# A change to a kernel

A Trainium2 kernel in Tile. Each change is traced through the code before it is run; then its result is given, and at the end why.

## The inputs

From the reference program:

~~~python
D_MODEL = 1024
BATCH = 1
SEQ = 512
DEPTH = 1
CTX_LEN = 256
GRID_W = 64
ROPE_BASE = 10000.0
NORM_EPS = 1e-6
DA_HEADS = 4
DA_QK_DIM = 64
DA_V_DIM = 2 * DA_QK_DIM
DA_WIDTH = DA_HEADS * DA_V_DIM
Q_BLOCK = 128
GLA_HEADS = 4
GLA_K_DIM = 64
GLA_V_DIM = 128
GLA_WIDTH = GLA_HEADS * GLA_V_DIM
GLA_GATE_RANK = 16
GLA_GATE_TAU = 16.0
GLA_CHUNK = 64
MIX_WIDTH = DA_WIDTH + GLA_WIDTH
IN_PROJ_SIZES = (DA_HEADS * 2 * DA_QK_DIM, DA_HEADS * 2 * DA_QK_DIM, DA_WIDTH,
                 GLA_HEADS * GLA_K_DIM, GLA_HEADS * GLA_K_DIM, GLA_WIDTH, GLA_WIDTH,
                 GLA_GATE_RANK, GLA_GATE_RANK)
IN_PROJ_DIM = sum(IN_PROJ_SIZES)
N_GROUPS = 4
EXPERTS_PER_GROUP = 8
N_EXPERTS = N_GROUPS * EXPERTS_PER_GROUP
TOP_K = 2
EXPERT_HIDDEN = 512
DISPATCH_BLOCK = 128
DEPTH_2 = 2
D_FF = 2816
FFN_RES_SCALE = 0.5
A_HEADS = 8
A_HEAD_DIM = 64
A_PATTERNS = ((128, 1), (512, 4), (2048, 16))
A_BLOCK = 128
B_HEADS = 4
B_HEAD_DIM = 128
B_CONV = 4
B_CHUNK = 64
C_GROUPS = 4
def setup_inputs(seed=0):
    out = dict(first_inputs(seed))
    for name, value in second_inputs(seed + 1).items():
        if name != "x":
            out[name + "_2"] = value
    return out
def setup_inputs(seed=0):
    import zlib
    import numpy as np
    out = dict(_drawn_inputs(seed))
    spreads = {}
    factors = {'norm_mix_g': 3.892,
     'da_lambda': 6.947,
     'da_subln_g': 36.155,
     'gla_gate_b': 3.247,
     'gla_norm_g': 8.0,
     'router_group_b': 44.168,
     'router_expert_b': 29.824,
     'odd_conv_b_2': 3.826,
     'odd_d_skip_2': 9.578,
     'norm_ffn_g': 8.0}
    for name, (base, spread) in spreads.items():
        noise = np.random.default_rng([zlib.crc32(name.encode()), seed]).standard_normal(out[name].shape)
        drawn = base * np.exp(spread * noise) if base else spread * noise
        out[name] = jnp.asarray(drawn.astype(out[name].dtype))
    for name, factor in factors.items():
        out[name] = (out[name] * factor).astype(out[name].dtype)
    return out
~~~

## The kernel

This version passes the check below. Parts that the changes do not touch are left out, as marked.

~~~python
from contextlib import ExitStack
import concourse.bass as bass
import concourse.tile as tile
from concourse import mybir
F32 = mybir.dt.float32
F32R = mybir.dt.float32r
I32 = mybir.dt.int32
AF = mybir.ActivationFunctionType
OP = mybir.AluOpType
AX = mybir.AxisListType
PSUM = bass.MemoryType.PSUM
EPS = 1e-6
D = 1024
KD = D // 128
# ... lines 15 to 17 left out
def const_array():
# ... lines 19 to 21 left out
    same = (p // 64) == (f // 64)
    parts = {"ident": p == f, "ones": np.ones((128, 128)), "bones": same, "bup": same & (p <= f),
             "blo": same & (p >= f), "up": p <= f, "sup": p < f}
    parts["iota8"] = np.arange(8)[None, :] - 8.0 + 0 * p
    parts["iota32"] = np.arange(32)[None, :] + 0.0 * p
    parts["slotcol"] = np.arange(16)[None, :] * 128.0 + p + 1
    parts["iota256"] = np.arange(256)[None, :] + 1.0 + 0 * p
    parts["neg"] = np.where(p > f, -1e30, 0.0)
    for s in range(6):
        b = 1 << s
        parts[f"lev{s}"] = (p // (2 * b) == f // (2 * b)) & (p // b % 2 == 0) & (f // b % 2 == 1)
    d = p + 384 - np.arange(512)[None, :]
    c = ((d >= 0) & (d <= 128)).astype(np.float64) + ((d >= 0) & (d % 4 == 0)) + ((d >= 0) & (d % 16 == 0))
    parts["lnc"] = 8 * np.where(c > 0, np.log(np.maximum(c, 1)), -1e30)
    arrs, n = [], 0
    for k, v in parts.items():
# ... lines 38 to 42 left out
    live = [[0, n, g] for g, n in streams]
# ... lines 44 to 56 left out
class Env:
# ... lines 58 to 63 left out
        at = (self.nc.sbuf_base + 31) // 32 * 32
# ... lines 65 to 77 left out
        self.held = {}
        self.low = heap
        self.zone = 16
        self.tmp = ctx.enter_context(tc.tile_pool(name="tmp", bufs=3))
        self.ps = ctx.enter_context(tc.tile_pool(name="ps", bufs=1, space=PSUM))
# ... lines 83 to 114 left out
    def g(self, name, dt=F32, n=1, brief=False):
# ... lines 116 to 119 left out
        for i in range(lo, hi - n + 1):
            if all(i + k in self.free_at for k in range(n)):
# ... lines 122 to 125 left out
                if best is None or age < best[0]:
                    best = (age, i)
        if best is None and brief and lo:
            return self.g(name, dt, n)
        assert best is not None, (name, n, sorted(self.free_at), [(v[1], v[3]) for v in self.held.values()])
# ... lines 131 to 135 left out
        self.held[id(ap)] = (ap, i, n, name)
        return ap
    def free(self, *aps):
        self.clock += 1
        for ap in aps:
            _, i, n, _ = self.held.pop(id(ap))
            for k in range(n):
                self.free_at[i + k] = self.clock
    def small(self, shape, name, dt=F32, bufs=2):
        return self.tmp.tile(shape, dt, name=name, bufs=bufs)
# ... lines 146 to 174 left out
    def bank(self, which="mm"):
        s = self.sets[which]
        s.append(s.pop(0))
        return self.ps.tile([128, 512], F32, tag=f"b{s[-1]}", name="bank", bufs=1)
    def aux(self):
        return self.bank("aux")
# ... lines 181 to 186 left out
    def lend(self, n, after=0):
# ... lines 188 to 193 left out
    def used_w(self, *views):
        for v in views:
            for i, (w, ap) in enumerate(self.lent):
                if w is v:
# ... lines 198 to 200 left out
    def load_w(self, src, kt, w, ring=None):
# ... lines 202 to 211 left out
        if ap is not None:
# ... lines 213 to 234 left out
        at.raw, at.split = v, split
# ... lines 236 to 298 left out
    def sum_squares(self, src, junk, parts=1):
        nc = self.nc
        ss = self.small([128, parts], "n_ss", bufs=4)
        w = src.shape[1] // parts
        for c in range(parts):
# ... lines 304 to 313 left out
    def norm_rows(self, src, gain=None, ss=None, xn=None):
        nc = self.nc
        if ss is None:
# ... lines 317 to 319 left out
        if gain is None:
# ... lines 321 to 380 left out
    at = E.load_split(w[:, c0:c0 + 256], KD, 256)
    for m in range(2):
        bank = E.bank()
# ... lines 384 to 387 left out
    at = E.load_split(w[:, c0:c0 + 128], KD, 128)
    bank = E.bank()
# ... lines 390 to 392 left out
    at = E.load_split(w[:, c0:c0 + 256], KD, 256, pw=256)
    for i in range(NT // 2):
        bank = E.bank()
# ... lines 396 to 400 left out
def conv4(E, bank, col, bias=0.0):
    nc = E.nc
    cv, th = E.g("cv"), E.g("th")
    nc.scalar.activation(cv, bank, AF.Identity, scale=col(3), bias=bias)
# ... lines 405 to 411 left out
    E.nc.scalar.activation(out, x, AF.Tanh, scale=0.5)
    E.nc.vector.scalar_tensor_tensor(out, out, 1.0, x, op0=OP.add, op1=OP.mult)
# ... lines 414 to 420 left out
def proj_32(E, bank, at, xh, xl):
    for k in range(KD):
        for x in (xh, xl):
            E.nc.tensor.matmul(bank[:64], at(k), x[:, k, :], start=k == 0 and x is xh, stop=k == KD - 1 and x is xl)
def proj_halves(E, jobs, xh, xl):
    for a, b in ((0, 256), (256, 512)):
        (at, banks), rest = jobs[0], jobs[1:]
        proj_32(E, banks[0][:, a:b], at, xh[:, :, a:b], xl[:, :, a:b])
        for at, banks in rest:
# ... lines 430 to 432 left out
class Ffn:
    def __init__(self, E, wg, wu, wd):
        self.E, self.wg, self.wu, self.wd = E, wg, wu, wd
# ... lines 436 to 439 left out
    def product(self, pg, pu, acts, view):
        E, nc = self.E, self.E.nc
        s = E.g("f_silu")
        nc.scalar.activation(s, pg, AF.Silu)
        nc.vector.tensor_tensor(s, s, pu, op=OP.mult)
# ... lines 445 to 447 left out
    def start(self, xh, xl):
        E = self.E
        acts = [[E.g("ah", F32R, 2), E.g("al", F32R, 2)] for m in range(2)]
        ws = [self.first, None]
        for a, b in ((0, 256), (256, 512)):
            banks = [[E.bank() if a == 0 else E.aux() for w in range(2)] for m in range(2)]
            for cc in range(2):
                if ws[cc] is None:
# ... lines 456 to 466 left out
        E, nc = self.E, self.E.nc
# ... lines 468 to 521 left out
class Even:
    def __init__(self, E, a):
        self.E, self.w, self.wout = E, a["even_w_in"], a["even_w_out"]
        self.a = a
    def preload(self):
        E = self.E
        self.first = [E.load_32(self.w[:, 3592 - 128:3592], pool=True), E.load_split(self.w[:, 2048:2304], KD, 256, pool=True)]
    def scalars(self, bank):
        E, nc, a = self.E, self.E.nc, self.a
# ... lines 531 to 565 left out
    def qkv(self, j, names, out):
        for nm in names:
            i0 = {"q": 0, "k": 4, "v": 8}[nm] + 2 * j
            yield from proj_T(self.E, self.w, 1536 + i0 * 128, self.xh, self.xl,
                              lambda m, bank: self.conv(nm, j, m, bank, out))
    def conv(self, nm, j, m, bank, out):
        cw = self.a["even_conv_cols"]
        i = {"q": 0, "k": 4, "v": 8}[nm] + 2 * j + m
        out[nm, m] = conv4(self.E, bank, lambda k: cw[:, k * 12 + i:k * 12 + i + 1])
    def start(self):
        E = self.E
# ... lines 577 to 587 left out
        E, nc = self.E, self.E.nc
# ... lines 589 to 597 left out
    def prep(self, h, q, k, v):
        E, nc = self.E, self.E.nc
        st = {}
        aux = lambda: E.bank(f"B{h % 2}")
# ... lines 602 to 609 left out
        pg = aux()
        for t in range(NT):
            nc.tensor.matmul(blk(pg, t), self.g[:, t, h:h + 1].to_broadcast([128, 128]), E.c("bup"),
                             start=True, stop=True)
        dt, qd = E.g("dt"), E.g("qd")
        for t in range(NT):
            nc.vector.tensor_scalar(blk(dt, t), blk(pg, t), self.gc[:, t, h:h + 1], 0.0, op0=OP.subtract, op1=OP.min)
        nc.scalar.activation(qd, pg, AF.Exp)
# ... lines 618 to 692 left out
        pu, pw = aux(), aux()
        for t in range(NT):
            nc.tensor.matmul(blk(pu, t), blk(y, t), blk(vb, t), start=True, stop=True)
# ... lines 696 to 698 left out
        nc.scalar.copy(vb, pu)
# ... lines 700 to 704 left out
        E, nc = self.E, self.E.nc
# ... lines 706 to 749 left out
        E, nc = self.E, self.E.nc
# ... lines 751 to 758 left out
    def finish(self, j):
        E, nc = self.E, self.E.nc
        sts, o, zg = self.pair(j), self.od, self.zg
# ... lines 762 to 792 left out
        E, nc = self.E, self.E.nc
# ... lines 794 to 805 left out
        E, nc = self.E, self.E.nc
# ... lines 807 to 851 left out
    def run(self, x, y, done, preload, before_out):
        E = self.E
# ... lines 854 to 857 left out
        E.nc.gpsimd.tensor_scalar(self.hw, self.hw, 0.5, None, op0=OP.mult)
        out = self.start()
        E.banks(mm=(0, 1), S=(0, 1), T=(2, 3, 4), B=(5, 6, 7), B0=(2, 3, 4), B1=(5, 6, 7))
# ... lines 861 to 864 left out
        nxt = {}
        weave((self.scan(self.pair(0)), 8), (chain(self.qkv(1, "kvq", nxt), self.gate(0)), 8))
        weave((self.finish(0), 2), (prep(2, nxt), 12), (prep(3, nxt), 12), (chain(self.gate(1), self.attn_proj(1)), 8))
        E.free(*x)
        weave((self.scan(self.pair(1)), 8), (self.attention(0), 24))
        E.banks(mm=(6, 7), S=(0, 1), T=(2, 3, 4), B=(5,))
        weave((self.attention(1), 18), (self.finish(1), 3), (out_part(E, self.wout, self.o, y, (0, 4)), 4))
        E.free(rare)
        E.banks(mm=range(0, 4), aux=range(4, 8))
        before_out()
        drain(out_part(E, self.wout, self.o, y, (2, 6), preload, done))
    def pair(self, j):
        return self.st[2 * j], self.st[2 * j + 1]
def out_part(E, w, o, y, first, preload=None, done=None):
# ... lines 879 to 904 left out
class Odd:
    def __init__(self, E, a):
        self.E, self.a, self.w = E, a, a["odd_w_in"]
    def preload(self):
        E = self.E
# ... lines 910 to 912 left out
        E = self.E
# ... lines 914 to 921 left out
        E, nc, a = self.E, self.E.nc, self.a
# ... lines 923 to 979 left out
    def group_BC(self, g, bT=None, cT=None):
        E, nc = self.E, self.E.nc
        if bT is None:
# ... lines 983 to 998 left out
    def quad_in(self, q, banks=None):
        E, nc = self.E, self.E.nc
        cw, cb = self.a["odd_conv_cols"], self.a["odd_conv_bias"]
        x = [E.g("x") for i in range(2)]
        xv = [t.rearrange("p (a c) -> p a c", a=2) for t in x]
        def evac(m, bank):
# ... lines 1005 to 1009 left out
            for i2 in range(2):
                nc.scalar.copy(xv[i2][:, :, m * 128:(m + 1) * 128],
                               p[:, i2 * 256:i2 * 256 + 256].rearrange("p (a c) -> p a c", a=2))
            E.free(cv)
        if banks is None:
# ... lines 1015 to 1026 left out
        E, nc = self.E, self.E.nc
# ... lines 1028 to 1110 left out
    def group_out(self, g, y, acc, done, preload=None):
        E, nc = self.E, self.E.nc
# ... lines 1113 to 1132 left out
        nxt = normed(0)
        for t in range(NT):
            oh, ol = nxt
            if t < NT - 1:
                nxt = normed(t + 1)
# ... lines 1138 to 1152 left out
    def run(self, x, acc, done, preload, before_out):
        E = self.E
        self.xh, self.xl = (t.rearrange("p (k t) -> p k t", k=KD) for t in x)
        self.start()
        E.banks(mm=(0, 1), aux=(2, 3), Q=(4, 5, 6, 7))
# ... lines 1158 to 1165 left out
        for g in range(4):
# ... lines 1167 to 1170 left out
            nxt = [E.g("yo") for t in range(NT)]
            weave((self.quad(2 * g + 1, y), 10), (ahead(g + 1), 6))
            prev, y = y, nxt
        weave((self.quad(7, y), 10), (self.group_out(2, prev, acc, done), 4))
        E.free(self.ac, self.idr, self.scal_ap)
        E.banks(mm=range(0, 4), aux=range(4, 8))
# ... lines 1177 to 1190 left out
class Mixer1:
    def __init__(self, E, a):
        self.E, self.a, self.w = E, a, a["w_in"]
    def mod_start(self):
        E, nc, a = self.E, self.E.nc, self.a
# ... lines 1196 to 1209 left out
        E, nc = self.E, self.E.nc
        bank = E.bank("M")
# ... lines 1212 to 1231 left out
        E, nc = self.E, self.E.nc
# ... lines 1233 to 1246 left out
        self.E.nc.sync.dma_start(t, bass.AP(tensor=d.tensor, offset=d.offset, ap=[[0, 128], [1, 1024]]))
        return t
    def inputs_start(self):
        E, nc, a = self.E, self.E.nc, self.a
# ... lines 1251 to 1272 left out
        E, nc = self.E, self.E.nc
# ... lines 1274 to 1284 left out
    def proj_T(self, c0, ncol, lat, ctx, at=None):
        E = self.E
        at = at or E.load_split(self.w[:, c0:c0 + ncol], KD, ncol)
        for m in range(ncol // 128):
            ms = (m * 128, m * 128 + 128)
            if lat is not None:
# ... lines 1291 to 1294 left out
            if ctx is not None:
# ... lines 1296 to 1300 left out
        E = self.E
        at = E.load_split(self.w[:, c0:c0 + 256], KD, 256, pw=256)
# ... lines 1303 to 1313 left out
        E = self.E
# ... lines 1315 to 1320 left out
        E, nc, a = self.E, self.E.nc, self.a
# ... lines 1322 to 1331 left out
        at = E.load_32(self.w[:, 3104 - 128:3104])
# ... lines 1333 to 1346 left out
        E, nc = self.E, self.E.nc
# ... lines 1348 to 1356 left out
        E, nc = self.E, self.E.nc
# ... lines 1358 to 1382 left out
    def gla_chain(self, d, ft, o):
        E, nc = self.E, self.E.nc
        tri = E.c("bup" if d == 0 else "blo")
        gs = self.gates[d]
        aux = lambda: E.bank(f"g{ft}")
# ... lines 1388 to 1391 left out
        for part, n, t0 in ((0, LC, 0), (1, NT, LC)):
# ... lines 1393 to 1397 left out
            banks.append((p, n * 128, part))
# ... lines 1399 to 1401 left out
        for p, w, part in banks:
            nch = w // 64
            c0 = 0 if part == 0 else 4
# ... lines 1405 to 1411 left out
            src = self.kc[:, ft * L:(ft + 1) * L] if part == 0 else self.kl[ft]
            nc.gpsimd.tensor_tensor(ke[:, :w], ke[:, :w], src, op=OP.mult)
            if part == 1:
# ... lines 1415 to 1422 left out
            o0 = 0 if part == 0 else L
# ... lines 1424 to 1438 left out
    def gla_states(self, d, ft, kt, ebl, qd, sc, o, aux):
        E, nc = self.E, self.E.nc
        order = list(range(12)) if d == 0 else [3, 2, 1, 0] + list(range(11, 3, -1))
        hs = [E.g("hist", brief=True) for i in range(2)]
        at = lambda c: blk(hs[c // 4], c % 4)
# ... lines 1444 to 1446 left out
        for i in range(0, 11, 4):
# ... lines 1448 to 1457 left out
            for i2 in steps:
                c, nxt = order[i2], order[i2 + 1]
                Sn = at(nxt - 4) if nxt >= 4 else blk(gst, i2 % 3)
# ... lines 1461 to 1484 left out
        E = self.E
# ... lines 1486 to 1494 left out
        E, nc = self.E, self.E.nc
# ... lines 1496 to 1517 left out
        E, nc = self.E, self.E.nc
# ... lines 1519 to 1523 left out
        E, nc, a = self.E, self.E.nc, self.a
# ... lines 1525 to 1547 left out
        E, nc = self.E, self.E.nc
# ... lines 1549 to 1557 left out
        E, nc = self.E, self.E.nc
# ... lines 1559 to 1572 left out
    def da_start(self):
        E, nc = self.E, self.E.nc
        zero = E.g("zero")
        nc.gpsimd.memset(zero, 0.0)
        self.qm = [[E.g("qm", F32R) for part in range(2)] for m in range(2)]
# ... lines 1578 to 1583 left out
        E = self.E
# ... lines 1585 to 1589 left out
        E, nc = self.E, self.E.nc
# ... lines 1591 to 1658 left out
    def out_part(self, ops, part, gt, h):
        E, nc = self.E, self.E.nc
        w = self.a["w_out"]
        r0 = part * 512
        ch = [E.load_split(w[r0 + k * 128:r0 + (k + 2) * 128, :], 2, D, pw=512) for k in range(0, 4, 2)]
        for t in range(NT):
            tt = slice(t * 128, (t + 1) * 128)
            if part == 0:
                h.append(E.g("h", n=2))
                nc.sync.dma_start(h[t], self.a["x"][0][tt, :])
            for c in range(2):
# ... lines 1670 to 1675 left out
                (nc.vector if part and t == NT - 1 else nc.gpsimd).tensor_tensor(h[t][:, cs], h[t][:, cs], y, op=OP.add)
# ... lines 1677 to 1681 left out
        E, nc, a = self.E, self.E.nc, self.a
        E.banks(mm=range(0, 4), aux=range(4, 7), M=(7,))
# ... lines 1684 to 1697 left out
        E.banks(mm=(0, 1), S=(2, 3, 4), T=(5, 6), aux=(5, 6), M=(7,))
# ... lines 1699 to 1703 left out
        E.banks(mm=(6, 7), aux=(0, 1, 2, 3, 4, 5))
        weave((self.gla_gates(), 7), (self.gla_q(), 2))
        E.borrow(3, 0)
        E.banks(mm=(6, 7), aux=(6, 7), g0=(0, 1, 2), g1=(3, 4, 5))
# ... lines 1708 to 1716 left out
        E.banks(mm=range(0, 4), aux=range(4, 8))
# ... lines 1718 to 1730 left out
CAP = 64
class Moe:
    ONCE = 4
    def __init__(self, E, a):
        self.E, self.a = E, a
    def bcast_rows(self, name, cols):
        E, nc = self.E, self.E.nc
# ... lines 1738 to 1744 left out
        E, nc = self.E, self.E.nc
# ... lines 1746 to 1753 left out
        E, nc, a = self.E, self.E.nc, self.a
# ... lines 1755 to 1775 left out
        E, nc = self.E, self.E.nc
# ... lines 1777 to 1779 left out
        self.tmp, self.cut = E.carve("rtmp", 4)
# ... lines 1781 to 1803 left out
    def route(self, lg):
        E, nc = self.E, self.E.nc
        io4, io8, io32 = E.c("iota8")[:, 0:4], E.c("iota8"), E.c("iota32")
        sm = lambda name, n=None: self.cut([128, NT] if n is None else [128, NT, n])
# ... lines 1808 to 1827 left out
        nc.vector.tensor_reduce(m2, es, axis=AX.X, op=OP.max)
        self.first_hot(o2, es, m2, 8, io8, "8")
        w0, w1 = kp(), kp()
        nc.vector.tensor_tensor(m2, m2, m1, op=OP.subtract)
        nc.scalar.activation(m2, m2, AF.Exp)
        nc.vector.tensor_scalar(w0, m2, 1.0, None, op0=OP.add)
        nc.vector.reciprocal(w0, w0)
        nc.vector.tensor_tensor(w0, w0, gs, op=OP.mult)
        nc.vector.tensor_tensor(w1, w0, m2, op=OP.mult)
        self.ws = (w0, w1)
        sh = [128, 2 * NT, 32]
        ee = self.cut(sh)
        for i, o in enumerate((o1, o2)):
            nc.vector.tensor_tensor(ee[:, i * NT:(i + 1) * NT, :].rearrange("p t (g e) -> p t g e", g=4),
                                    og.unsqueeze(3).to_broadcast([128, NT, 4, 8]),
                                    o.unsqueeze(2).to_broadcast([128, NT, 4, 8]), op=OP.mult)
        et, run = self.cut([128, NT, 32]), self.cut([128, NT + 1, 32])
        nc.gpsimd.memset(run[:, 0, :], 0.0)
        nc.vector.tensor_tensor(et, ee[:, 0:NT, :], ee[:, NT:2 * NT, :], op=OP.add)
        for t in range(NT):
            nc.vector.tensor_tensor(run[:, t + 1, :], run[:, t, :], et[:, t, :], op=OP.add)
        flat = lambda v: v.rearrange("p t e -> p (t e)")
        p = E.aux()
        nc.tensor.matmul(p[:, 0:128], E.c("sup"), flat(et), start=True, stop=False)
        nc.tensor.matmul(p[:, 0:128], E.ones, flat(run[:, 0:NT, :]), start=False, stop=True)
        p2 = E.aux()
        nc.tensor.matmul(p2[:, 0:32], E.ones, run[:, NT, :], start=True, stop=True)
        e, r = self.cut([128, 2 * NT]), self.cut([128, 2 * NT])
        prod = [self.cut(sh) for i in range(2)]
        nc.vector.tensor_tensor(prod[0], ee, io32.unsqueeze(1).to_broadcast(sh), op=OP.mult)
        nc.vector.tensor_reduce(e, prod[0], axis=AX.X, op=OP.add)
        nc.vector.tensor_scalar(e, e, float(CAP), 1.0, op0=OP.mult, op1=OP.add)
        nc.vector.tensor_tensor(prod[1].rearrange("p (i t) e -> p i (t e)", i=2), ee.rearrange("p (i t) e -> p i (t e)", i=2),
                                p[:, 0:128].unsqueeze(1).to_broadcast([128, 2, 128]), op=OP.mult)
        nc.vector.tensor_reduce(r, prod[1], axis=AX.X, op=OP.add)
        self.slots = self.keep([128, 2 * NT])
        nc.vector.tensor_tensor(e, e, r, op=OP.add)
        nc.vector.scalar_tensor_tensor(self.slots, r, float(CAP), e, op0=OP.is_lt, op1=OP.mult)
        self.after = (ee, r, p2, prod[0])
    def rest(self):
        E, nc = self.E, self.E.nc
        ee, r, p, prod = self.after
        cnt = self.cut([128, 32])
        nc.vector.tensor_copy(cnt, p[:, 0:32])
        ext = self.cut([128, 32])
        nc.vector.tensor_scalar(ext, cnt, float(CAP), None, op0=OP.is_gt)
        for m in range(2, T // CAP):
            nc.vector.scalar_tensor_tensor(ext, cnt, float(m * CAP), ext, op0=OP.is_gt, op1=OP.add)
        p2 = E.aux()
        nc.tensor.transpose(p2[:32, 0:128], ext, E.ident)
        extT = self.cut([32, 128])
        nc.vector.tensor_copy(extT, p2[:32, 0:128])
        p3 = E.aux()
        nc.tensor.matmul(p3[:, 0:32], extT, E.c("sup")[:32, 0:32], start=True, stop=True)
        nc.tensor.matmul(p3[:, 32:64], extT, E.c("up")[:32, 0:32], start=True, stop=True)
        before = self.cut([128, 32])
        self.upto = self.keep([128, 32])
        nc.vector.tensor_copy(before, p3[:, 0:32])
        nc.vector.tensor_copy(self.upto, p3[:, 32:64])
        self.ovs = self.keep([128, 2 * NT])
        b = self.cut([128, 2 * NT])
        nc.vector.tensor_tensor(prod, ee, before.unsqueeze(1).to_broadcast([128, 2 * NT, 32]), op=OP.mult)
        nc.vector.tensor_reduce(b, prod, axis=AX.X, op=OP.add)
        nc.vector.tensor_scalar(b, b, float(CAP), 1.0 - CAP, op0=OP.mult, op1=OP.add)
        nc.vector.tensor_tensor(b, b, r, op=OP.add)
        nc.vector.scalar_tensor_tensor(self.ovs, r, float(CAP), b, op0=OP.is_ge, op1=OP.mult)
        self.srow = [self.bcast_rows(f"srow{i}", self.slots[:, i * NT:(i + 1) * NT]) for i in range(2)]
        self.wrow = [self.bcast_rows(f"wrow{i}", self.ws[i]) for i in range(2)]
        E.free(self.tmp)
    def hots(self, slots, offset, width):
        E, nc = self.E, self.E.nc
        iota = E.c("iota256")[:, 0:width]
        hots = E.g("hot", F32R, max(1, NT * width // 512))
        sc = slots
        if not isinstance(offset, int) or offset:
            sc = E.small([128, 2 * NT], "hsc", bufs=4)
            nc.vector.tensor_scalar(sc, slots, float(offset) if isinstance(offset, int) else offset, None, op0=OP.subtract)
        for t in range(NT):
            f, oh = E.g("hotf"), hots[:, t * width:(t + 1) * width]
            nc.vector.tensor_scalar(f[:, :width], iota, sc[:, t:t + 1], None, op0=OP.is_equal)
# ... lines 1908 to 1919 stand in the diff
                nc.tensor.matmul(p[:, :width], self.xh[t][:, ks], ohs[t], start=t == 0, stop=False)
# ... lines 1921 to 1927 stand in the diff
        j, c = E.g("cj"), E.g("comb", F32R)
        ws = E.small([128, 2], "ws", bufs=4)
        for i in range(2):
            nc.vector.scalar_tensor_tensor(j, srow[i], col, self.wrow[i], op0=OP.is_equal, op1=OP.mult,
                                           accum_out=ws[:, i:i + 1])
        nc.vector.tensor_scalar(j, srow[0], col, None, op0=OP.is_equal)
        nc.vector.scalar_tensor_tensor(c, srow[1], col, j, op0=OP.is_equal, op1=OP.add)
# ... lines 1935 to 1946 stand in the diff
                    for e in range(2):
                        nc.tensor.matmul(bank[half(e), :], xv[:, k, s0 + e * 64:s0 + e * 64 + 64], ws[e][:, kk, :],
                                         start=k == 0, stop=k == KD - 1)
                E.used_w(*ws)
        s = E.g("es")
        nc.scalar.activation(s, pg, AF.Silu)
        nc.vector.tensor_tensor(s, s, pu, op=OP.mult)
        pt = E.aux()
        for k in range(4):
            E.transpose(blk(pt, k), blk(s, k))
        E.free(s)
        hT = E.g("ehT")
        nc.scalar.copy(hT, pt)
        then()
        c, wcol = self.scatter_hot(self.srow, self.slotcol[:, e0 // 2:e0 // 2 + 1])
        po = [E.bank(), E.bank()]
        for q in range(2):
            ws = [E.load_w(a["expert_w_down"][e0 + e][q * 256:(q + 1) * 256, :], 2, 1024)[0] for e in range(2)]
            for kk in range(2):
                k = 2 * q + kk
                for n in range(2):
                    for e in range(2):
                        nc.tensor.matmul(po[n][half(e), :], hT[:, k * 128 + e * 64:k * 128 + e * 64 + 64],
                                         ws[e][:, kk, n * 512:(n + 1) * 512], start=k == 0, stop=k == 3)
            E.used_w(*ws)
        E.free(hT)
        return c, self.weighted(po, wcol)
    def weighted(self, po, wcol):
        E, nc = self.E, self.E.nc
        out = []
        for n in range(2):
            f, hi, lo = E.g("yf"), E.g("yh", F32R), E.g("yl", F32R)
            nc.vector.scalar_tensor_tensor(f, po[n], wcol, self.gate[:, n * 512:n * 512 + 512], op0=OP.mult, op1=OP.mult)
            nc.scalar.copy(hi, f)
            nc.vector.tensor_tensor(lo, f, hi.bitcast(F32), op=OP.subtract)
            E.free(f)
            out.append((hi, lo))
        return out
    def combine(self, parts, h, t):
        E, nc = self.E, self.E.nc
        for n in range(2):
            p = E.bank()
            for i, (c, ys) in enumerate(parts):
                for j, y in enumerate(ys[n]):
                    nc.tensor.matmul(p, blk(c, t), y, start=i == 0 and j == 0, stop=i == len(parts) - 1 and j == 1)
            hh = h[t][:, n * 512:n * 512 + 512]
            nc.vector.tensor_tensor(hh, hh, p, op=OP.add)
        if t == NT - 1:
            for c, ys in parts:
                E.free(c, *ys[0], *ys[1])
    def overflow(self, h):
        E, nc, a = self.E, self.E.nc, self.a
        orow = [self.bcast_rows(f"orow{i}", self.ovs[:, i * NT:(i + 1) * NT]) for i in range(2)]
        j = E.const.tile([128, 1], F32, name="ovj")
        off = E.const.tile([128, 1], F32, name="ovoff")
        col = E.const.tile([128, 1], F32, name="ovcol")
        le = E.const.tile([128, 32], F32, name="ovle")
        ef = E.const.tile([128, 1], F32, name="ovef")
        ints = E.const.tile([128, 2], I32, name="ovint")
        nc.vector.memset(j, 0.0)
        ring = E.ring[:3]
        nc.vector.tensor_copy(ints[:, 0:1], self.upto[:, 31:32])
        n = nc.values_load(ints[0:1, 0:1], min_val=0, max_val=2 * T // CAP)
        with self.E.tc.For_i(0, n, 1):
            nc.vector.tensor_scalar(off, j, float(CAP), None, op0=OP.mult)
            nc.vector.tensor_tensor(col, off, self.slotcol[:, 0:1], op=OP.add)
            nc.vector.tensor_scalar(le, self.upto, j, None, op0=OP.is_le)
            nc.vector.tensor_reduce(ef, le, axis=AX.X, op=OP.add)
            nc.vector.tensor_copy(ints[:, 1:2], ef)
            e = nc.values_load(ints[0:1, 1:2], engines=[mybir.EngineType.SP], min_val=0, max_val=NE - 1)
            xe, xv = self.gather(self.hots(self.ovs, off, CAP), CAP)
            pg, pu = E.bank(), E.bank()
            for nm, bank in (("expert_w_gate", pg), ("expert_w_up", pu)):
                for q in range(2):
                    w = E.load_w(a[nm][bass.ds(e, 1), q * 512:(q + 1) * 512, :].rearrange("a k f -> (a k) f"), 4, 512, ring)[0]
                    for kk in range(4):
                        k = 4 * q + kk
                        nc.tensor.matmul(bank[:CAP, :], xv[:, k, :CAP], w[:, kk, :], start=k == 0, stop=k == KD - 1)
            E.free(xe)
            s = E.g("es")
            nc.scalar.activation(s[:CAP], pg[:CAP], AF.Silu)
            nc.vector.tensor_tensor(s[:CAP], s[:CAP], pu[:CAP], op=OP.mult)
            pt = E.aux()
            for k in range(4):
                nc.tensor.transpose(pt[:, k * 64:k * 64 + 64], blk(s, k)[:CAP, :], E.ident[:CAP, :CAP])
            E.free(s)
            hT = E.g("ehT")
            nc.scalar.copy(hT[:, 0:256], pt[:, 0:256])
            c, wcol = self.scatter_hot(orow, col)
            po = [E.bank(), E.bank()]
            for q in range(2):
                w = E.load_w(a["expert_w_down"][bass.ds(e, 1), q * 256:(q + 1) * 256, :].rearrange("a k f -> (a k) f"),
                             2, 1024, ring)[0]
                for kk in range(2):
                    k = 2 * q + kk
                    for m in range(2):
                        nc.tensor.matmul(po[m][:CAP, :], hT[:, k * 64:k * 64 + 64], w[:, kk, m * 512:(m + 1) * 512],
                                         start=k == 0, stop=k == 3)
            E.free(hT)
            ys = []
            for m in range(2):
                y = E.g("oy")
                nc.vector.scalar_tensor_tensor(y[:CAP], po[m][:CAP], wcol[:CAP], self.gate[:CAP, m * 512:m * 512 + 512],
                                               op0=OP.mult, op1=OP.mult)
                ys.append(y)
            for t in range(NT):
                for m in range(2):
                    p = E.bank()
                    nc.tensor.matmul(p, blk(c.bitcast(F32), t)[:CAP], ys[m][:CAP], start=True, stop=True)
                    hh = h[t][:, m * 512:m * 512 + 512]
                    nc.vector.tensor_tensor(hh, hh, p, op=OP.add)
            E.free(c, *ys)
            nc.vector.tensor_scalar(j, j, 1.0, None, op0=OP.add)
        E.free(*orow)
    def run(self, h, gate, gains, preload, done):
        E, nc = self.E, self.E.nc
        self.gate = gate
        self.slotcol = E.c("slotcol")
        E.zone = 24
# ... lines 2066 to 2077 stand in the diff
                gains()
            parts.append(self.pair(g * 4 + 2, xv, 128))
            E.free(xe)
            if g == 7:
                E.less_raw()
                E.zone = 16
                self.overflow(h)
                E.free(self.keep_, *self.srow, *self.wrow, gate, *self.xh, *self.xl)
                preload()
            for t in range(NT):
                self.combine(parts, h, t)
                if g == 7:
                    done(t)
NAMES = ["x", "c", "ctx", "c_ctx", "w_ada", "b_ada", "norm_mix_g", "norm_ffn_g", "w_in", "da_lambda", "da_subln_g",
         "gla_gate_w2", "gla_gate_b", "gla_norm_g", "w_out", "router_group_w", "router_group_b", "router_expert_w",
         "router_expert_b", "expert_w_gate", "expert_w_up", "expert_w_down", "final_norm_g", "norm_w_2",
         "ffn_w_gate_2", "ffn_w_up_2", "ffn_w_down_2", "even_w_in_2", "even_conv_w_2", "even_a_log_2",
         "even_dt_bias_2", "even_head_norm_w_2", "even_w_out_2", "odd_w_in_2", "odd_conv_w_2", "odd_conv_b_2",
         "odd_dt_bias_2", "odd_a_log_2", "odd_d_skip_2", "odd_out_norm_w_2", "odd_w_out_2"]
FIRST = {"w_ada", "w_in", "w_out", "gla_gate_w2", "gla_gate_b", "da_lambda", "router_group_w", "router_expert_w",
         "expert_w_gate", "expert_w_up", "expert_w_down", "even_w_in_2", "even_conv_w_2", "even_w_out_2", "odd_w_in_2",
         "odd_conv_w_2", "odd_w_out_2"}
HEAP = 68
def body(tc, args, out):
    a = {}
    for n, ap in args.items():
        a[n[:-2] if n.endswith("_2") else n] = ap[0] if n in FIRST else ap
    with ExitStack() as ctx:
        E = Env(ctx, tc, a["cst"], 5, 8, HEAP)
        nc = E.nc
        m1, moe = Mixer1(E, a), Moe(E, a)
        h = m1.run(moe)
        a["even_conv_cols"] = E.cols("ecw", a["even_conv_w"].rearrange("k (i p) -> (k i) p", p=128))
        a["odd_conv_cols"] = E.cols("ocw", a["odd_conv_w"].rearrange("k (i p) -> (k i) p", p=128))
        a["odd_conv_bias"] = E.cols("ocb", a["odd_conv_b"].rearrange("a (i p) -> (a i) p", p=128))
        fw = lambda l, i: Ffn(E, a["ffn_w_gate"][l, i], a["ffn_w_up"][l, i], a["ffn_w_down"][l, i])
        ffns = [[fw(l, i) for i in range(2)] for l in range(2)]
        even, odd = Even(E, a), Odd(E, a)
        for name in ("even_conv_cols", "odd_conv_cols", "odd_conv_bias"):
            nc.gpsimd.tensor_scalar(a[name], a[name], 0.5, None, op0=OP.mult)
        nw = a["norm_w"]
        st = {}
        def gains():
            st["g"] = g1, g12, sq1 = [E.gain_row(a["final_norm_g"]), E.gain_row(nw[0, 0]), E.g("gain", n=2)]
            nc.gpsimd.tensor_tensor(g12, g12, g1, op=OP.mult)
            nc.gpsimd.tensor_tensor(sq1, g1, g1, op=OP.mult)
        def ahead():
            ffns[0][0].preload(True)
            st["x"] = E.new_x()
        def done(t):
            E.norm_twice(h[t], t, *st["g"], *st["x"])
            if t < 2:
                ffns[0][0].first[t].split()
        moe.run(h, m1.gt2, gains, ahead, done)
        E.free(*st["g"])
        x = st["x"]
        def sub(part, gi, scale, nxt, ahead, **kw):
            y = {}
            st = {}
            def done(t):
                if t == 0:
                    st["g"] = E.gain_row(nw[gi[0], gi[1]])
                    if nxt is not None:
                        st["n"] = E.gain_row(nw[nxt[0], nxt[1]])
                        st["x"] = E.new_x()
                r = E.add_norm(h[t], [y[t, 0], y[t, 1]], st["g"], scale, t == NT - 1, nxt is not None)
                if nxt is not None:
                    E.norm_to_T(h[t], t, st["n"], *st["x"], *r)
                else:
                    nc.sync.dma_start(out[0, t * 128:(t + 1) * 128, :], h[t])
            part.run(x, y, done, ahead, **kw)
            E.free(st["g"])
            if nxt is not None:
                E.free(st["n"])
            return st.get("x")
        x = sub(ffns[0][0], (0, 1), 0.5, (0, 2), even.preload)
        E.spill(h)
        x = sub(even, (0, 3), 1.0, (0, 4), ffns[0][1].preload, before_out=lambda: E.unspill(h))
        x = sub(ffns[0][1], (0, 5), 0.5, (1, 0), ffns[1][0].preload)
        x = sub(ffns[1][0], (1, 1), 0.5, (1, 2), odd.preload)
# ... lines 2158 to 2176 left out
~~~

## The check

Each version is built for the chip and then run in the instruction-level simulator with its race detector on. The run must end, and the outputs must be finite and agree with the reference within bounds. A version can fail by a data race, a semaphore race, a deadlock, NaN or inf, wrong values, a read of memory that it has not written, or a refusal by the build. The simulator fills memory that was never written with NaN and refuses most reads of bytes that still belong to an earlier tile. Tile gives a tile its slot at its first write; tiles of one tag take their slots in the order in which the code first writes them, while other ready work may be reordered; a deadlock over slots is found when the kernel is built. The race detector takes semaphore waits and drains, with what follows from them, as order. Queue order serves between TensorE's matmuls and transposes, except in the row-tile case below; on another engine it does not order a compute instruction's write after an earlier compute instruction's read, whatever the distance. It also counts as data races, when nothing orders them, two engines on one PSUM bank and 32-partition quadrant, reads included; two matmuls from different row tiles of one tiling mode into one bank and quadrant; and two Pool instructions in which different Q7 cores both read or both write the same 16 partitions, the cores being counted from each operand's start partition. A wait on an engine's compute instruction covers its earlier compute instructions. Most reads of SBUF or PSUM bytes last written under another tensor's name are refused, padding included.

## Change 1, to the kernel above

~~~diff
--- before.py
+++ after.py
@@ -1908,12 +1908,12 @@
             nc.vector.scalar_tensor_tensor(oh, iota, sc[:, NT + t:NT + t + 1], f[:, :width], op0=OP.is_equal, op1=OP.add)
             E.free(f)
         return hots
-    def gather(self, hots, width, xe=None):
+    def gather(self, hots, width, xe=None, part=None):
         E, nc = self.E, self.E.nc
         ohs = [hots[:, t * width:(t + 1) * width] for t in range(NT)]
         xe = xe if xe is not None else E.g("xe", n=KD * width // 512)
         xv = xe.rearrange("p (k s) -> p k s", k=KD)
-        for k in range(KD):
+        for k in range(KD) if part is None else range(4 * part, 4 * part + 4):
             p = E.bank()
             ks = slice(k * 128, (k + 1) * 128)
             for t in range(NT):
@@ -1921,7 +1921,8 @@
                 nc.tensor.matmul(p[:, :width], self.xl[t][:, ks], ohs[t], start=False, stop=t == NT - 1)
             nc.scalar.activation(xv[:, k, :width], p[:, :width], AF.Identity, scale=self.A[:, k:k + 1],
                                  bias=self.B[:, k:k + 1])
-        E.free(hots)
+        if part != 0:
+            E.free(hots)
         return xe, xv
     def scatter_hot(self, srow, col):
         E, nc = self.E, self.E.nc
@@ -1935,12 +1936,14 @@
         nc.vector.tensor_tensor(ws[:, 0:1], ws[:, 0:1], ws[:, 1:2], op=OP.add)
         E.free(j)
         return c, ws[:, 0:1]
-    def pair(self, e0, xv, s0, then=lambda: None):
+    def pair(self, e0, xv, s0, half1=lambda: None, then=lambda: None):
         E, nc, a = self.E, self.E.nc, self.a
         half = lambda e: slice(e * 64, e * 64 + 64)
         pg, pu = E.bank(), E.bank()
-        for nm, bank in (("expert_w_gate", pg), ("expert_w_up", pu)):
-            for q in range(2):
+        for q in range(2):
+            if q:
+                half1()
+            for nm, bank in (("expert_w_gate", pg), ("expert_w_up", pu)):
                 ws = [E.load_w(a[nm][e0 + e][q * 512:(q + 1) * 512, :], 4, 512)[0] for e in range(2)]
                 for kk in range(4):
                     k = 4 * q + kk
@@ -2066,12 +2069,14 @@
         E.more_raw(self.ONCE)
         xe = E.g("xe", n=4)
         self.route(self.lg)
-        nxt = self.gather(self.hots(self.slots, 0, 256), 256, xe)
+        hot0 = self.hots(self.slots, 0, 256)
+        nxt = self.gather(hot0, 256, xe, 0)
         for g in range(8):
             xe, xv = nxt
             if g < 7:
                 hots = self.hots(self.slots, (g + 1) * 256, 256)
-            parts = [self.pair(g * 4, xv, 0, self.rest if g == 0 else lambda: None)]
+            parts = [self.pair(0, xv, 0, lambda: self.gather(hot0, 256, xe, 1), self.rest) if g == 0 else
+                     self.pair(g * 4, xv, 0)]
             if g < 7:
                 nxt = self.gather(hots, 256)
             else:
~~~

### Trace

**Step 1: the hunks.**
- `gather` gains `part`. With `part` set it walks four values of k, either 0–3 or 4–7. It takes one `E.bank()` per k and writes `xv[:, k, :width]`.
- `E.free(hots)` is skipped when `part == 0`, so the two heap units of `hot0` stay held longer.
- `pair` gains `half1` before `then`. Its loops swap: q becomes outer, and gate/up becomes inner. `half1()` runs between q = 0 and q = 1. It touches the banks of `pg` and `pu`, and the order of the weight loads.
- `run` names `hot0`, gathers part 0 up front, and gives the g = 0 pair a `half1` that gathers part 1 and a `then` of `self.rest`. The other g call `self.pair(g * 4, xv, 0)`.

**Step 2: arguments and closures.** Is any call still passing `rest` into the wrong slot? The g = 0 call is `self.pair(0, xv, 0, lambda: ..., self.rest)`, so `half1` is the gather and `then` is `rest`. The second call, `self.pair(g * 4 + 2, xv, 128)`, takes both defaults. The lambda reads `xe` when it is called, inside the g = 0 trip. At that point `xe, xv = nxt` has bound the same AP that was passed to `gather`, and `E.free(xe)` comes later. The value returned by the lambda is dropped, and `xv` is the same rearranged view of the same buffer. The overflow call `self.gather(self.hots(self.ovs, off, CAP), CAP)` has `part=None`, so it runs all eight k and frees. This place is sound.

**Step 3: the halves of `xe`.** Is any k read before it is written? Part 0 writes k = 0, 1, 2, 3. At q = 0 the matmuls read k = 4·0 + kk = 0..3. Part 1 writes k = 4..7 and is called at `if q:` before the q = 1 matmuls read 4..7. In program order every read follows its write. One dependency is set down for later: the q = 1 matmul with kk = 2 reads `xv[:, 6, ...]`, which the activation of gather k = 6 produces, and kk = 3 reads k = 7.

**Step 4: the accumulation groups.** Does the swapped loop break start/stop? In `pg`, k runs 0..3 at q = 0 and 4..7 at q = 1, with `start=k == 0, stop=k == KD - 1`. `pu` does the same in another bank. The two expert halves write partitions 0–63 and 64–127, which are different quadrants, and the Trainium skill's PSUM page makes the zero region one bank by the quadrants written. Two groups open in different banks do not clear each other. The flags hold, but both groups are now open across the call to `half1()`.

**Step 5: which banks does `half1` take?** `bank` does `s.append(s.pop(0))` and returns a new tile with `tag=f"b{s[-1]}"`, `bufs=1`. Every `E.bank()` rotates the `mm` set. The last setting printed before `moe.run` is in `Mixer1.run`: `E.banks(mm=range(0, 4), aux=range(4, 8))`, which is four banks. Lines 1718 to 1730 are left out, and no printed line of `Moe` resets the sets. The same split is set again at the end of `Even.run` and `Odd.run`.

By hand, with the set standing at [0, 1, 2, 3] when the gather begins (any starting rotation gives the same pattern):
- Part 0 takes four banks: k = 0 → b0, k = 1 → b1, k = 2 → b2, k = 3 → b3. The rotation is back where it began.
- `self.hots` takes no bank.
- `pg, pu = E.bank(), E.bank()` gives pg = b0, pu = b1.
- At q = 0, sixteen matmuls go into pg and pu each count their own half: kk = 0..3, e = 0, 1, eight per bank. That makes sixteen in all.
- `half1()` then takes: k = 4 → b2, k = 5 → b3, k = 6 → b0, k = 7 → b1.

So `p` for k = 6 is a second tile under tag `b0` while `pg` is unfinished, and `p` for k = 7 is a second tile under tag `b1` while `pu` is unfinished.

**Step 6: can the k = 6 tile get its slot?** Tag `b0` has one slot, because `bufs=1`. `pg` took it at its first matmul, k = 0. The slot comes back only after every access to `pg`: its q = 1 matmuls (k = 4..7) and then `nc.scalar.activation(s, pg, AF.Silu)`. The first matmul of gather k = 6 must wait for that release.

Could the scheduler save it by moving the q = 1 matmuls ahead of gather k = 6? The matmuls of `pg` with k = 4 and 5 could move, since their inputs come from b2 and b3. The matmul of `pg` with k = 6 reads `xv[:, 6, ...]`. That is written by the activation `nc.scalar.activation(xv[:, k, :width], p[:, :width], ...)` at k = 6, which reads the tile waiting for b0.

The cycle is: gather k = 6 waits for the release of `pg`; the release of `pg` waits for its k = 6 matmul; that matmul waits for gather k = 6. It is a data dependency, so no reordering breaks it. The k = 7 tile and `pu` form the same cycle on b1.

**Step 7: the earlier form.** Before the change all eight gather banks came and went before `pg` was taken, and nothing between `pg` and its Silu called `E.bank()`. Weight loads take SBUF, not a printed bank. `rest` and `pt` use `E.aux()`, on banks 4–7. The overlap is therefore new.

**Step 8: the heap.** `hot0` (4·256/512 = 2 units) is now alive together with the g = 1 `hots` (2 units), plus one `hotf`. It is freed in part 1, before `es`, `ehT`, the `srow`/`wrow` rows, and `comb` are taken. The growth is two units over a short stretch, and the total cannot be formed, since the body of `g` and the other holdings are partly left out. An assertion there is possible but not indicated.

**Step 9: weight loads.** The order becomes gate q0, up q0, gate q1, up q1. Each pair of views is handed to `E.used_w(*ws)` after its own use, as the printed lines show, so no load is held across `half1()`. `load_w` itself is left out.

**Step 10: weighing.** Operands, flags, closures and read order hold. The slot cycle on tags b0 and b1 follows from four `mm` banks against six tiles wanted at once (two open accumulators and four gather tiles), with the k = 6 and k = 7 gathers feeding the very accumulators that hold their slots. It exists on every schedule. The one escape would be a larger `mm` set made in the unprinted lines of the first mixer. The forecast is that the build finds a deadlock over PSUM slots while scheduling the first pair, ahead of any simulation.

Verdict before the run: it deadlocks (chance of passing: 5 in 100).

### Result

The version deadlocked.

~~~text
DeadlockException: Deadlock detected!
Tile hsc_6245 (needed by I-6246, InstTensorScalarPtr from kernel.py::1904) is waiting for a slot of tag 'hsc' (without tag= or offset=, a tile's tag is its name) of pool 'tmp' (bufs=4); all of that tag's slots are held by hsc_4725, hsc_5105, hsc_5485, hsc_5865.
Tile bank_4320 (needed by I-4321, InstMatmult from kernel.py::1920) is waiting for a slot of tag 'b0' of pool 'ps' (bufs=1); all of that tag's slots are held by bank_4270.
Tile bank_4330 (needed by I-4331, InstMatmult from kernel.py::1920) is waiting for a slot of tag 'b1' of pool 'ps' (bufs=1); all of that tag's slots are held by bank_4271.
If the tiles on a line above must be live at the same time, raise bufs= for their tag or give some of them another tag.
  line 2178, in kernel: with tile.TileContext(nc) as tc:
~~~

## Trying a fix

Steps 5 and 6 found it: bank_4320 and bank_4330 are the k = 6 and k = 7 gather tiles, while bank_4270 and bank_4271 are pg and pu on b0 and b1. hsc_6245 likely waits downstream. Those two tiles need banks outside mm.

~~~diff
--- before.py
+++ after.py
@@ -1915,5 +1915,5 @@
         xv = xe.rearrange("p (k s) -> p k s", k=KD)
         for k in range(KD) if part is None else range(4 * part, 4 * part + 4):
-            p = E.bank()
+            p = E.aux() if part and k >= 6 else E.bank()
             ks = slice(k * 128, (k + 1) * 128)
             for t in range(NT):
~~~

Gathers 4 and 5 keep b2 and b3; gathers 6 and 7 take the two aux banks after the two used by route, so its count bank stays untouched until rest reads it. pt and the next aux tile then reuse route's banks in program order. The aux set is likely 4 to 7. The heap assertions already passed while tracing. A race in the unprinted weight loading remains the main risk, judged small. Chance of passing: 87 in 100.

The patched version passed the check.

The run confirms that no slot cycle is left and that `hsc` needed no change of its own; the patched version was not run on a chip. The patch cures the fault and keeps both halves of the split. "Those two tiles need banks outside mm" is too strong: b2 and b3 are released after gathers 4 and 5. The claims about route's aux banks guess at the set's size and at left-out lines. The printed code shows no other place to mend.

## Why change 1 failed

Rule, from the code: `bank` rotates its set and returns `tag=f"b{s[-1]}"` with `bufs=1`, so a second tile of a tag waits until every access to the first is done. That wait can never end where the second tile's result feeds the first one's remaining matmuls. Before the change these lines were protected because all eight gathers were issued before `pg` and `pu` were taken.

On a chip. The build stops while the instructions are being ordered, so no program exists and nothing reaches a chip.

The trace in hindsight. The forecast was right. Step 6 decided it, on the rotation that step 5 worked out by hand.

Step 10 is false at "six tiles wanted at once". The tiles for k = 4 and 5 end with their own activations, so four banks are enough in number. The fault is the fixed rotation onto b0 and b1 while `pg` and `pu` are open.

Step 5 rested on left-out lines for the size of `mm`, and said so; the message bears it out. Step 8's doubt about space is settled: the patched version holds the same two extra units and is built. The `hsc` wait was not foreseen.

To carry over. When a step that rotates through one-slot bank tags is moved between the first and last access of a tile from the same set, such as an open accumulator, count the rotation by hand. Check whether a tile that lands on that tile's tag also feeds any access that must finish before the slot is released.
